# A change to a kernel

A Trainium2 kernel in raw Bass. Each change is traced through the code before it is run; then its result is given, and at the end why.

## The inputs

From the reference program:

~~~python
D_MODEL = 1024
BATCH = 1
SEQ = 1024
DEPTH = 1
DEC_BATCH = 8
DEC_SEQ = 8
PAST_LEN = 1024
PAGE_SIZE = 128
N_HEADS = 16
HEAD_DIM = 64
N_KV_HEADS = 4
GQA_GROUP = N_HEADS // N_KV_HEADS
WINDOW = 128
ATTN_BLOCK = WINDOW
Q_DIM = N_HEADS * HEAD_DIM
KV_DIM = N_KV_HEADS * HEAD_DIM
N_BUCKETS = 32
MAX_EXACT = N_BUCKETS // 2
MAX_DISTANCE = 128
D_CONV = D_MODEL
CONV_WIDTH = 31
N_GROUPS = 4
EXPERTS_PER_GROUP = 8
N_EXPERTS = N_GROUPS * EXPERTS_PER_GROUP
TOP_K = 2
D_EXPERT = 256
MOE_BLOCK = 128
EPS = 1e-6
IN_DIM = 2 * D_CONV + Q_DIM + 2 * KV_DIM + 2 * D_MODEL
SPLITS = [D_CONV, 2 * D_CONV, 2 * D_CONV + Q_DIM, 2 * D_CONV + Q_DIM + KV_DIM,
          2 * D_CONV + Q_DIM + 2 * KV_DIM, 2 * D_CONV + Q_DIM + 2 * KV_DIM + D_MODEL]
kernel_name = "hybrid_conformer_swa_hmoe_step"
_drawn_inputs = setup_inputs
def setup_inputs(seed: int = 0) -> dict:
    key = jax.random.key(seed)
    ks = jax.random.split(key, 28)
    def nrm(k, shape, scale):
        return jax.random.normal(k, shape, jnp.float32) * scale
    return {
        "x_prompt": nrm(ks[0], (BATCH, SEQ, D_MODEL), 1.0),
        "x_sample": nrm(ks[1], (DEC_BATCH, DEC_SEQ, D_MODEL), 1.0),
        "state_conv": nrm(ks[2], (DEC_BATCH, CONV_WIDTH - 1, D_CONV), 0.5),
        "cache_k": nrm(ks[3], (DEC_BATCH, WINDOW, N_KV_HEADS, HEAD_DIM), 1.0),
        "cache_v": nrm(ks[4], (DEC_BATCH, WINDOW, N_KV_HEADS, HEAD_DIM), 1.0),
        "norm_attn_g": 1.0 + nrm(ks[5], (D_MODEL,), 0.05),
        "w_in": nrm(ks[6], (D_MODEL, IN_DIM), D_MODEL ** -0.5),
        "q_norm_g": 1.0 + nrm(ks[7], (HEAD_DIM,), 0.05),
        "k_norm_g": 1.0 + nrm(ks[8], (HEAD_DIM,), 0.05),
        "rel_bias": nrm(ks[9], (N_BUCKETS, N_HEADS), 0.5),
        "attn_sinks": nrm(ks[10], (N_HEADS,), 0.5),
        "w_dw": nrm(ks[11], (CONV_WIDTH, D_CONV), CONV_WIDTH ** -0.5),
        "b_dw": nrm(ks[12], (D_CONV,), 0.02),
        "conv_ln_g": 1.0 + nrm(ks[13], (D_CONV,), 0.05),
        "conv_ln_b": nrm(ks[14], (D_CONV,), 0.02),
        "w_conv_out": nrm(ks[15], (D_CONV, D_MODEL), D_CONV ** -0.5),
        "b_conv_out": nrm(ks[16], (D_MODEL,), 0.02),
        "w_attn_out": nrm(ks[17], (Q_DIM, D_MODEL), Q_DIM ** -0.5),
        "w_out": nrm(ks[18], (D_MODEL, D_MODEL), D_MODEL ** -0.5),
        "norm_ffn_g": 1.0 + nrm(ks[19], (D_MODEL,), 0.05),
        "w_grp": nrm(ks[20], (D_MODEL, N_GROUPS), D_MODEL ** -0.5),
        "b_grp": nrm(ks[21], (N_GROUPS,), 0.01),
        "w_router": nrm(ks[22], (D_MODEL, N_EXPERTS), D_MODEL ** -0.5),
        "b_router": nrm(ks[23], (N_EXPERTS,), 0.01),
        "w_gate": nrm(ks[24], (N_EXPERTS, D_MODEL, D_EXPERT), D_MODEL ** -0.5),
        "w_up": nrm(ks[25], (N_EXPERTS, D_MODEL, D_EXPERT), D_MODEL ** -0.5),
        "w_down": nrm(ks[26], (N_EXPERTS, D_EXPERT, D_MODEL), D_EXPERT ** -0.5),
    }
def setup_inputs(seed=0):
    import zlib
    import numpy as np
    out = dict(_drawn_inputs(seed))
    spreads = {}
    factors = {'q_norm_g': 2.931,
     'attn_sinks': 7.774,
     'conv_ln_b': 3.376,
     'b_grp': 23.667,
     'b_router': 2.704}
    for name, (base, spread) in spreads.items():
        noise = np.random.default_rng([zlib.crc32(name.encode()), seed]).standard_normal(out[name].shape)
        drawn = base * np.exp(spread * noise) if base else spread * noise
        out[name] = jnp.asarray(drawn.astype(out[name].dtype))
    for name, factor in factors.items():
        out[name] = (out[name] * factor).astype(out[name].dtype)
    return out
~~~

## The kernel

This version passes the check below. Parts that the changes do not touch are left out, as marked.

~~~python
from contextlib import ExitStack
import numpy as np
import concourse.bass as bass
from concourse import mybir
F32 = mybir.dt.float32
F16 = mybir.dt.float16
I32 = mybir.dt.int32
U32 = mybir.dt.uint32
ALU = mybir.AluOpType
ACT = mybir.ActivationFunctionType
AX = mybir.AxisListType
ds = bass.ds
P = 128
D = 1024
KC = D // P
SEQ = 1024
NSEQ, DSEQ = 8, 8
T = SEQ + NSEQ * DSEQ
NT = SEQ // P
TT = NT + 1
TP = TT * P
THIRD = 364
TM = 3 * THIRD
TS = NSEQ * DSEQ
HS = TS // 2
SU = 8
HD, NH, NKV = 64, 16, 4
GQ = NH // NKV
KVW = NKV * HD
QKVW = D + 2 * KVW
WIN = 128
SW = WIN + HS
NB = 32
RW = 383
COPIES = 32
TAPS = 31
HIST = TAPS - 1
SLEN = HIST + DSEQ
GLU_W = HIST + SEQ + NSEQ * SLEN
COL_A, COL_B, COL_Q, COL_GA, COL_GB = 0, D, 2 * D, 2 * D + QKVW, 3 * D + QKVW
IN_DIM = 4 * D + QKVW
NG, EPG = 4, 8
# ... lines 43 to 48 stand in the diff
RP = 8 + NE
EPS = 1e-6
NEG = -1.0e30
S_X, S_W, S_H = 64.0, 128.0, 32.0
UNSCALE = 1.0 / (S_X * S_W)
class OnChip:
    pass
def mm3(pe, out, stat, mov, start, stop):
    pe.matmul(out, stat[0], mov[0], start=start, stop=False)
    pe.matmul(out, stat[0], mov[1], start=False, stop=False)
    return pe.matmul(out, stat[1], mov[0], start=False, stop=stop)
def rows_on_partitions(ap, count, width):
    return bass.AP(tensor=ap.tensor, offset=ap.offset, ap=[[0, count], [1, width]])
def high_weights(g):
    return g.big[:, 0:KC * QKVW // 2].bitcast(F16).rearrange("p (k n) -> p k n", k=KC)
def attention_phase(nc, sem, g, A):
    with ExitStack() as c:
        def sb(name, shape, dt):
            return c.enter_context(nc.sbuf_tensor(name, shape, dt))
        def ps(name, shape, dt):
            return c.enter_context(nc.psum_tensor(name, shape, dt))
        w_h, w_l = high_weights(g), g.w_qkv_l
        lent_h, lent_l = (buf[:].rearrange("p k n -> p (k n)").bitcast(F32) for buf in (g.oT_h, g.oT_l))
        x_in = lent_h[:, 0:4 * D].rearrange("p (a n) -> p a n", a=4)
        xg = lent_l[:, 0:2 * D].rearrange("p (a n) -> p a n", a=2)
# ... lines 74 to 122 left out
        w_high, w_low, sum_done, mean_done, rstd_done, xg_done, xT_done, x_high, xT_free = (
            sem("n_" + n) for n in ("w_high", "w_low", "sum", "mean", "rstd", "xg", "xT", "high", "xT_free"))
# ... lines 125 to 201 left out
        def _(pool):
# ... lines 203 to 218 left out
            for i0 in range(0, P, COPIES):
                pool.dma_start(bias[i0:i0 + COPIES],
                               bass.AP(tensor=A["dist_dram"].tensor, offset=P - 1 - i0,
# ... lines 222 to 230 left out
            for b4 in range(4):
                for r in range(GQ):
                    row = (b4 * GQ + r) * DSEQ
                    for own, first, count in ((0, 0, WIN), (1, WIN + b4 * DSEQ, DSEQ)):
                        pool.dma_start(g.s_bias[row:row + DSEQ, :, first:first + count],
                                       bass.AP(tensor=A["dist_dram"].tensor, offset=r * RW + P - 1 + own * WIN,
                                               ap=[[NH * RW - 1, DSEQ], [GQ * RW, NKV], [1, count]])).then_inc(sbias_ld, 16)
                    pool.dma_start(g.s_nsink[row:row + DSEQ, :],
                                   bass.AP(tensor=A["attn_sinks"].tensor, offset=r,
                                           ap=[[0, DSEQ], [GQ, NKV]]),
                                   allow_slow_non_contiguous=True).then_inc(ssnk_ld, 16)
            with pool.Fori(2, TT) as t:
# ... lines 243 to 246 left out
        def _(act):
# ... lines 248 to 255 left out
            def x_turned(t):
                act.wait_ge(xT_done, t + 1)
# ... lines 258 to 274 left out
            def split_qkv(t):
# ... lines 276 to 279 left out
                for half in range(2):
                    r = slice(half * HD, (half + 1) * HD)
# ... lines 282 to 352 left out
            with act.Fori(1, NT - 1) as t:
# ... lines 354 to 357 left out
        def _(dve):
# ... lines 359 to 361 left out
            dve.tensor_tensor(by_dist[:], psP[0:NH, 0:RW], mask[:], ALU.add).then_inc(dist_done, 1)
            def x_scale(t):
                dve.wait_ge(sum_done, t + 1)
                dve.tensor_scalar(x_ms[:, t:t + 1], x_ss[:, t:t + 1], 1.0 / D, EPS, ALU.mult, ALU.add).then_inc(mean_done, 1)
                dve.wait_ge(rstd_done, t + 1)
                dve.scalar_tensor_tensor(xg[:, t % 2], x_in[:, t % 4], x_rstd[:, t:t + 1], x_gain,
# ... lines 368 to 376 left out
            def mean_squares(t):
                dve.wait_ge(sq_done, t + 1)
                dve.tensor_reduce(ss[:], sq[:].rearrange("p (h d) -> p h d", d=HD), AX.X, ALU.add).then_inc(ss_done, 1)
                dve.wait_ge(ss_done, t + 1)
                dve.tensor_scalar(ms[:], ss[:], 1.0 / HD, EPS, ALU.mult, ALU.add).then_inc(ms_done, 1)
# ... lines 382 to 399 left out
            def split_qkv(t):
# ... lines 401 to 404 left out
                for half in range(2):
                    r = slice(half * HD, (half + 1) * HD)
# ... lines 407 to 411 left out
            def logits(t, grp, lo):
                n, s = 4 * t + grp, grp % 2
                dve.wait_ge(s_done, n + 1)
                dve.scalar_tensor_tensor(prob[:, s, :, lo:], psS[:, s, :, lo:], 1.0 / (S_X * S_X * 8.0),
                                         bias[:, grp * GQ:(grp + 1) * GQ, lo:], op0=ALU.mult,
                                         op1=ALU.add).then_inc(s_free, 1)
# ... lines 418 to 425 left out
            def denominator(t, grp):
# ... lines 427 to 429 left out
                dve.tensor_tensor(dent[:, s], den[:, s], esk[:, s], ALU.add).then_inc(dent_done, 1)
# ... lines 431 to 474 left out
            dve.memset(g.oT_h[:, :, T:TP], 0.0).then_inc(setup_done, 1)
            dve.memset(g.oT_l[:, :, T:TP], 0.0).then_inc(setup_done, 1)
# ... lines 477 to 507 left out
            with dve.Fori(1, NT) as t:
# ... lines 509 to 514 left out
        def _(pe):
# ... lines 516 to 519 left out
            def x_turn(t):
# ... lines 521 to 523 left out
                for k in range(KC):
                    last = pe.transpose(psT[:, k, :], xg[:, t % 2, k * P:(k + 1) * P], g.ident[:])
                last.then_inc(xT_done, 1)
            def early_pieces(t, pair):
                pe.wait_ge(w_low, 2 * pair + 2)
                for nb in range(3):
                    cols = slice(nb * 512, (nb + 1) * 512)
# ... lines 531 to 535 left out
            def half_piece(t, nb, half):
                if half == 0:
                    pe.wait_ge(proj_free, 3 * t + nb)
                cols = slice(nb * 512, (nb + 1) * 512)
# ... lines 540 to 653 left out
            with pe.Fori(1, NT - 1) as t:
# ... lines 655 to 661 left out
def conv_phase(nc, sem, g, A):
    with ExitStack() as c:
        def sb(name, shape, dt):
            return c.enter_context(nc.sbuf_tensor(name, shape, dt))
# ... lines 666 to 724 left out
        def sample_oT(buf, r):
            rows = slice((r % 2) * HD, (r % 2 + 1) * HD)
            return buf[rows, :, SEQ:SEQ + TS].rearrange("d (a g e) n -> d a g e n", a=2, e=2)[:, :, :, r // 2]
# ... lines 728 to 760 left out
        def _(sp):
# ... lines 762 to 765 left out
            sp.sem_inc(w_ld, 16 * W32)
            with sp.Fori(W32, NP) as n:
# ... lines 768 to 771 left out
        def _(pool):
            pool.wait_ge(setup, 1)
            with pool.Fori(0, KC) as k:
# ... lines 775 to 791 left out
        def _(act):
# ... lines 793 to 803 left out
            def first_taps(k, p):
                act.wait_ge(glu_done, 2 * k + 1)
                act.wait_ge(even_done, k)
                act.sem_inc(taps_go, 1)
# ... lines 808 to 811 left out
                act.sem_inc(taps_go, 1)
                act.activation(y_odd, glu[:, p, 1:1 + SEQ], ACT.Copy,
                               scale=taps[:, ds(k, 1), 1:2].rearrange("p a b -> p (a b)")).then_inc(odd_done, 1)
            def sample_taps(k, p):
                act.wait_ge(glu_done, 2 * k + 2)
                act.sem_inc(taps_go, 1)
# ... lines 818 to 903 left out
            with act.Fori(1, KC // 2) as u:
# ... lines 905 to 944 left out
        def _(dve):
            dve.memset(glu[:, :, 0:HIST], 0.0).then_inc(setup, 1)
            dve.memset(ones[:], 1.0 / D).then_inc(setup, 1)
            dve.sem_inc(w_low, W32 - 1)
            dve.sem_inc(glu_free, 2)
# ... lines 950 to 954 left out
            def gated(i):
                dve.wait_ge(ex_mm, 2 * i + 2)
                dve.wait_ge(gb_out, i + 1)
                dve.scalar_tensor_tensor(thirds(gate_b[:]), thirds(gate_b[:]), 1.0, psa[:, :, 0:THIRD], op0=ALU.add,
                                         op1=ALU.mult).then_inc(v_out, 1)
            def chunk(k, p):
# ... lines 961 to 963 left out
                dve.scalar_tensor_tensor(glu[:, p, HIST:HIST + SEQ], th[:, 0:SEQ], 1.0, a_s[:, 0:SEQ],
                                         op0=ALU.add, op1=ALU.mult).then_inc(glu_done, 1)
                seqs = glu[:, p, HIST + SEQ:].rearrange("p (b n) -> p b n", b=NSEQ)
                dve.scalar_tensor_tensor(seqs[:, :, HIST:], th[:, SEQ:T].rearrange("p (b i) -> p b i", b=NSEQ), 1.0,
                                         a_s[:, SEQ:T].rearrange("p (b i) -> p b i", b=NSEQ),
                                         op0=ALU.add, op1=ALU.mult).then_inc(glu_done, 1)
            def sample_operands():
                for a in range(2):
                    rows = slice(a * HD, (a + 1) * HD)
                    dve.wait_ge(s_q_high, a + 1)
                    dve.scalar_tensor_tensor(s_qT_l[rows], ps_q[:, a], g.gq64[0:HD, 0:1], s_qT_h[rows],
                                             op0=ALU.mult, op1=ALU.subtract).then_inc(s_q_low, 1)
                dve.wait_ge(s_kn_high, 2)
                for a in range(2):
                    rows = slice(a * HD, (a + 1) * HD)
                    dve.scalar_tensor_tensor(s_kn_l[rows], ps_k[:, a], S_X, s_kn_h[rows],
# ... lines 980 to 989 left out
            def sample_softmax():
                for grp in range(NKV):
                    dve.wait_ge(s_mm, grp + 1)
                    dve.scalar_tensor_tensor(s_p[:, 2 * grp:2 * grp + 2], ps_s[:, grp % 2], 1.0 / (S_X * S_X * 8.0),
                                             g.s_bias[:, grp:grp + 1].to_broadcast([P, 2, SW]),
                                             op0=ALU.mult, op1=ALU.add).then_inc(s_logit, 1)
# ... lines 996 to 1006 left out
                dve.memset(y[:, :, T:TM], 0.0).then_inc(setup, 1)
# ... lines 1008 to 1010 left out
                dve.tensor_tensor(s_st[:, 5], s_st[:, 3], s_st[:, 4], ALU.add).then_inc(s_stat, 1)
# ... lines 1012 to 1036 left out
            def conv(k, p, u, first=False):
                seqs = glu[:, p, HIST + SEQ:].rearrange("p (b n) -> p b n", b=NSEQ)
                y_p = row(y, k)[:, 0:SEQ]
                y_s = row(y, k)[:, SEQ:T]
# ... lines 1041 to 1043 left out
                for j in range(2, TAPS):
# ... lines 1045 to 1048 left out
                    dve.scalar_tensor_tensor(y_j, glu[:, p, j:j + SEQ], tap, y_j, op0=ALU.mult,
                                             op1=ALU.add).then_inc(tap_done, 1)
# ... lines 1051 to 1061 left out
                dve.tensor_reduce(y_s, prods, AX.X, ALU.add).then_inc(tap_done, 1)
                dve.wait_ge(tap_done, NTAP * k + TAPS - 2)
                dve.tensor_tensor(y_p, y_p, y_odd, ALU.add).then_inc(tap_done, 1)
                dve.wait_ge(tap_done, NTAP * k + NTAP)
                dve.sem_inc(glu_free, 1)
# ... lines 1067 to 1083 left out
            with dve.Fori(1, KC // 2) as u:
# ... lines 1085 to 1101 left out
            dve.tensor_scalar(thirds(var), psb[:, :, 0:THIRD], EPS, None, ALU.add).then_inc(v_done, 1)
# ... lines 1103 to 1109 left out
            dve.tensor_scalar(var, var, -0.5, 1.5, ALU.mult, ALU.add).then_inc(r_done, 1)
# ... lines 1111 to 1113 left out
            def swish_low(k):
                dve.wait_ge(zi, k + 1)
                dve.wait_ge(zt, k + 1)
                dve.scalar_tensor_tensor(row(y, k), slot(work, k), 1.0, slot(work2, k), op0=ALU.add,
# ... lines 1118 to 1139 left out
        def _(pe):
            def product(n, pos, out, done, by_col, some=(0, 1, 2)):
                pe.wait_ge(w_low, n + W32)
                for s in some:
                    cols = slice(s * THIRD, (s + 1) * THIRD)
# ... lines 1145 to 1155 left out
            def half(j):
                return slice(HD * (j // 2), HD * (j // 2) + HD)
# ... lines 1158 to 1165 left out
            def sample_scores():
# ... lines 1167 to 1169 left out
                for grp in range(NKV):
                    r, heads = half(grp), slice(32 * (grp % 2), 32 * (grp % 2) + 32)
# ... lines 1172 to 1196 left out
            def sample_values():
# ... lines 1198 to 1200 left out
                for u in range(SU):
                    grp, h = u // 2, u % 2
                    cols = slice(grp * HD, (grp + 1) * HD)
                    for b4 in range(4):
                        rows = slice(32 * b4, 32 * b4 + 32)
                        mm3(pe, ps_o[rows, u], (s_pT_h[:, u, rows], s_pT_l[:, u, rows]),
                            (s_v_h[:, 4 * h + b4, cols], s_v_l[:, 4 * h + b4, cols]), True, False)
                        last = mm3(pe, ps_o[rows, u], (s_pn_h[:, u, rows], s_pn_l[:, u, rows]),
# ... lines 1209 to 1252 left out
            with pe.Fori(1, KC // 2) as u:
# ... lines 1254 to 1283 left out
def merge_phase(nc, sem, g, A):
    with ExitStack() as c:
        def sb(name, shape, dt):
            return c.enter_context(nc.sbuf_tensor(name, shape, dt))
# ... lines 1288 to 1325 left out
        def _(pool):
            by_chunk = A["gates"].rearrange("(i j) p n -> j p i n", i=2)
            with pool.Fori(0, KC) as j:
# ... lines 1329 to 1337 left out
        def _(act):
            act.sem_inc(out_a, 3)
# ... lines 1340 to 1355 left out
            with act.Fori(0, KC - 2) as j:
# ... lines 1357 to 1360 left out
            with act.Fori(KC - 2, KC) as j:
# ... lines 1362 to 1365 left out
        def _(dve):
            dve.memset(g.mT_h[:, :, TM:TP], 0.0).then_inc(lo, 1)
            dve.memset(g.mT_l[:, :, TM:TP], 0.0).then_inc(lo, 1)
            dve.sem_inc(g_used, 2)
            dve.sem_inc(w_low, 2)
            dve.sem_inc(w_free, 2)
# ... lines 1372 to 1380 left out
            def step(j, s):
# ... lines 1382 to 1384 left out
                dve.scalar_tensor_tensor(slot(u, n), gate_cols(j, 0, s), 1.0, slot(conv, n), op0=ALU.add,
                                         op1=ALU.mult).then_inc(u_done, 1)
                dve.wait_ge(u_done, n + 1)
                dve.scalar_tensor_tensor(slot(m, n), gate_cols(j, 1, s), UNSCALE, slot(u, n), op0=ALU.mult,
                                         op1=ALU.add).then_inc(m_done, 1)
# ... lines 1390 to 1392 left out
            def chunk(j):
# ... lines 1394 to 1397 left out
                dve.sem_inc(g_used, 1)
            with dve.Fori(0, KC - 2) as j:
                low(j)
                chunk(j)
            with dve.Fori(KC - 2, KC) as j:
                chunk(j)
        @block.tensor
        def _(pe):
            with pe.Fori(0, KC) as j:
                with pe.Fori(0, 3) as s:
# ... lines 1408 to 1416 left out
                pe.sem_inc(w_free, 1)
def ffn_phase(nc, sem, g, A):
    with ExitStack() as c:
        def sb(name, shape, dt):
            return c.enter_context(nc.sbuf_tensor(name, shape, dt))
        def ps(name, shape, dt):
            return c.enter_context(nc.psum_tensor(name, shape, dt))
        GU = 2 * DE
        HK = KC // 2
        W_GU, W_DN = KC * GU, 2 * D
        wo_h, wo_l = g.wo_h, g.wo_l
        xnT_f = g.xnT[:].rearrange("p a k n -> p (a k n)").bitcast(F32)
        big_f = g.big[:]
        gu32_a = sb("e_gu32", [P, 2, KC, GU], F32)
        d32_a = sb("e_d32", [P, 2, 2, D], F32)
        gu32 = [gu32_a[:, 0], gu32_a[:, 1]] + [s[:, 0:W_GU].rearrange("p (k n) -> p k n", k=KC) for s in (xnT_f, big_f)]
        d32 = [d32_a[:, 0], d32_a[:, 1]] + [s[:, W_GU:W_GU + W_DN].rearrange("p (k n) -> p k n", k=2)
                                            for s in (xnT_f, big_f)]
        gu = sb("e_gu", [P, 2, 2, KC, GU], F16)
        d = sb("e_d", [P, 2, 2, 2, D], F16)
        gu_h, gu_l, d_h, d_l = gu[:, 0], gu[:, 1], d[:, 0], d[:, 1]
        rest = W_GU + W_DN
        xg = xnT_f[:, rest:rest + 2 * D].rearrange("p (a n) -> p a n", a=2)
        th, sg, hid = (xnT_f[:, rest + 2 * D + i * DE:rest + 2 * D + (i + 1) * DE] for i in range(3))
        hT = xnT_f[:, rest + 2 * D + 3 * DE:rest + 2 * D + 4 * DE].bitcast(F16).rearrange("p (a k n) -> p a k n", a=2, k=2)
        hT_h, hT_l = hT[:, 0], hT[:, 1]
# ... lines 1443 to 1448 stand in the diff
        r_l = sb("o_r_l", [P, KC, RP], F16)
        rb = sb("o_rb", [P, RP], F32)
        hn = sb("o_hn", [P, 2, D], F32)
        y_o = hn
        room = sb("o_room", [P, W_GU + W_DN], F32)
        gu32.append(room[:, 0:W_GU].rearrange("p (k n) -> p k n", k=KC))
        d32.append(room[:, W_GU:].rearrange("p (k n) -> p k n", k=2))
        x_in = room[:, 0:3 * D].rearrange("p (a n) -> p a n", a=3)
        gain = room[:, 3 * D:4 * D]
        hnT_f = room[:, 4 * D:5 * D]
        hnT = hnT_f.bitcast(F16).rearrange("p (a k n) -> p a k n", a=2, k=KC)
        hnT_h, hnT_l = hnT[:, 0], hnT[:, 1]
        small = room[:, 5 * D:]
        lg = small[:, 0:TT * RP].rearrange("p (t n) -> p t n", n=RP)
        oh = small[:, TT * RP:TT * RP + 8 * NE].rearrange("p (k t n) -> p k t n", k=2, n=NE)
        picked = small[:, TT * RP + 8 * NE:TT * RP + 16 * NE].rearrange("p (k t n) -> p k t n", k=2, n=NE)
        em = picked[:, 0].rearrange("p t (g e) -> p t g e", g=NG)
        es = small[:, TT * RP + 16 * NE:TT * RP + 16 * NE + TT * EPG].rearrange("p (t n) -> p t n", n=EPG)
        r32 = hnT_f[:, 0:KC * RP].rearrange("p (k n) -> p k n", k=KC)
        ss = sb("o_ss", [P, 1], F32)
        ms = sb("o_ms", [P, 1], F32)
        rstd = sb("o_rstd", [P, 1], F32)
        iota = sb("r_iota", [P, NE], F32)
        upper = sb("r_upper", [P, P], F32)
# ... lines 1473 to 1476 left out
        gix = sb("r_gix", [P, TT, 8], U32)
# ... lines 1478 to 1481 left out
        eix = sb("r_eix", [P, TT, 8], U32)
# ... lines 1483 to 1491 left out
        base = sb("r_base", [P, 2, TT], F32)
        dest = sb("r_dest", [P, 2, TT], U32)
        pair = sb("r_pair", [P, 2, TT, 2], F32)
        ctl = sb("r_ctl", [1, NBLK + NOV + 1], I32)
        cnt = gain[0:1, 0:5 * NE].rearrange("p (a n) -> p a n", a=5)
        cnt_i = gain[0:1, 5 * NE:6 * NE + 2].bitcast(I32)
        late = gain[0:1, 7 * NE:7 * NE + 4 * NOV].rearrange("p (a n) -> p a n", a=4)
        cmp = hnT_f[0:1, 0:NOV * NE].rearrange("p (b n) -> p b n", b=NOV)
        psH = ps("o_psH", [P, 2, D], F32)
        psT = ps("o_psT", [P, KC, P], F32)
        psM = ps("o_psM", [P, 512], F32)
        psN = ps("o_psN", [P, 512], F32)
        psR = psM[:, 0:TT * NE].rearrange("p (t n) -> p t n", n=NE)
        psC = psH[:, 1, 0:NE]
        psX = psN[:, 0:2 * P].rearrange("p (k n) -> p k n", k=2)
        psL = psN[:, 2 * P:2 * P + RP]
        psG = psH[:, 0].rearrange("p (a n) -> p a n", a=2)
        psY = psH[:, 1]
        r_ld, rb_ld, gain_ld, iota_ld, upper_ld, unused_st = (
            sem("o_" + n) for n in ("r_ld", "rb_ld", "gain_ld", "iota_ld", "upper_ld", "unused_st"))
        x_ld = (sem("o_x_ld0"), sem("o_x_ld1"), sem("o_x_ld2"))
        mm, h_done, sum_done, mean_done, rstd_done, hn_done, hn_st, h_st = (
            sem("o_" + n) for n in ("mm", "h", "sum", "mean", "rstd", "hn", "hn_st", "h_st"))
        T_done, T_high, T_low, l_mm, l_done, r_cut = (
            sem("o_" + n) for n in ("T", "T_high", "T_low", "l_mm", "l", "r_cut"))
        picked_done = sem("r_picked")
# ... lines 1518 to 1523 stand in the diff
        d_ld = tuple(sem("e_d_ld" + n) for n in "abcdx")
        xg_ld = (sem("e_xg_ld0"), sem("e_xg_ld1"))
        y_st = (sem("e_y_st0"), sem("e_y_st1"))
        gu_high, gu_low = (sem("e_gu_high0"), sem("e_gu_high1")), (sem("e_gu_low0"), sem("e_gu_low1"))
        d_high, d_low = sem("e_d_high"), sem("e_d_low")
        xT_done, xT_high, xT_low, gu_mm, th_done, sg_done, hid_done = (
            sem("e_" + n) for n in ("xT", "xT_high", "xT_low", "gu_mm", "th", "sg", "hid"))
        hT_done, hT_high, hT_low, y_mm, y_out = (sem("e_" + n) for n in ("hT", "hT_high", "hT_low", "y_mm", "y_out"))
        idx_done, idx_y_done = sem("e_idx"), sem("e_idx_y")
        block = c.enter_context(nc.Block())
        halves = (slice(0, HK), slice(HK, KC))
        BATCHES = ((0, 4), (4, 7), (7, TT))
        PICKS = (1, 2, 4)
        MARKS = (1, 3, 6)
        def staged(i, v=0):
            if i < 7:
                return ((0, 16), (1, 16), (0, 32), (1, 32), (2, 16), (3, 16), (4, 16))[i]
            f = (i - 7) % 4
            return f, 16 * (v + (i - 7) // 4) + (48 if f < 2 else 32)
        def token(b):
            return pairs.bitcast(U32)[:, ds(b, 1), 0]
        def weight(b):
            return pairs[:, ds(b, 1), 1]
        def rounds(eng):
# ... lines 1548 to 1550 left out
        def _(sp):
# ... lines 1552 to 1556 left out
            def store_h(t):
                sp.wait_ge(h_done, t + 1)
                sp.dma_start(A["y_all"][t * P:(t + 1) * P, :], x_in[:, t % 3]).then_inc(h_st, 16)
# ... lines 1560 to 1566 left out
                    sp.wait_ge(d_low, used)
                sp.dma_start(d32[f], A["w_dn"][b].rearrange("p (k n) -> p k n", k=2)).then_inc(d_ld[f], 16)
            load_x(0)
            sp.dma_start(r32, A["w_rt"]).then_inc(r_ld, 16)
            sp.dma_start(gain, rows_on_partitions(A["norm_ffn_g"], P, D)).then_inc(gain_ld, 16)
            load_x(1)
            sp.dma_start(rb[:], rows_on_partitions(A["b_rt"], P, RP)).then_inc(rb_ld, 16)
            load_x(2)
            sp.dma_start(iota[:], A["c_iota"]).then_inc(iota_ld, 16)
            sp.dma_start(upper[:], A["c_upper"]).then_inc(upper_ld, 16)
            sp.dma_start(A["pair_dram"].rearrange("(p n) a -> p (n a)", p=P), A["c_unused"]).then_inc(unused_st, 16)
            load_expert(0, 0, 0)
            load_expert(1, 1, 0)
            for t in range(TT):
                store_h(t)
                if t + 3 < TT:
                    load_x(t + 3)
                if t == 4:
                    load_expert(2, 0, 1)
                if t == 6:
                    load_expert(3, 1, 2)
            sp.wait_ge(mm, TT)
            load_expert(4, 2, 0)
            load_expert(5, 3, 0)
            by_column = A["pair_dram"].rearrange("(p n) a -> n p a", p=P)
# ... lines 1592 to 1597 stand in the diff
                col = sp.value_load(ctl[0:1, NBLK + i:NBLK + i + 1], min_val=0, max_val=NCOL - 1)
                sp.dma_start(pairs[:, NE + 2 * i + 1], by_column[ds(col, 1)].rearrange("n p a -> (n p) a")).then_inc(late_ld, 16)
            sp.wait_ge(h_st, 16 * TT)
            sp.wait_ge(l_mm, TT)
            load_expert(6, 4, 0)
            for b in range(7, 12):
                load_expert(b, (b - 7) % 4, b - 3 if b > 10 else b - 4)
            def load_any(b, f):
                e = sp.value_load(ctl[0:1, ds(b, 1)], min_val=0, max_val=NE - 1)
                for half in range(2):
                    sp.wait_ge(gu_low[half], b - 3)
                    sp.dma_start(gu32[f][:, halves[half]].rearrange("p k n -> p (k n)"),
                                 A[("w_gu0", "w_gu1")[half]][ds(e, 1)].rearrange("a p n -> (a p) n")).then_inc(gu_ld[f][half], 16)
                sp.wait_ge(d_low, b - 3)
                sp.dma_start(d32[f].rearrange("p k n -> p (k n)"),
                             A["w_dn"][ds(e, 1)].rearrange("a p n -> (a p) n")).then_inc(d_ld[f], 16)
            with sp.Fori(1, few) as v:
                for q in range(4):
                    load_any(4 * v + 8 + q, (q + 1) % 4)
        @block.gpsimd
        def _(pool):
            def root(t):
                pool.wait_ge(mean_done, t + 1)
                pool.wait_ge(hn_done, t)
                pool.tensor_tensor(rstd[:], ms[:], g.neg_half[:, 0:1], ALU.pow).then_inc(rstd_done, 1)
            def store_hn(t):
                pool.wait_ge(hn_done, t + 1)
                pool.wait_ge(hn_st, 16 * t)
                pool.dma_start(A["hn_dram"][t * P:(t + 1) * P, :], hn[:, t % 2]).then_inc(hn_st, 16)
            def scatter_pairs(n):
                pool.wait_ge(slots_done, n + 1)
                for t in range(*BATCHES[n]):
                    rows = P if t < NT else TS
                    for k in range(2):
# ... lines 1632 to 1651 stand in the diff
                pool.sem_inc(scatter_go, 1)
# ... lines 1653 to 1658 stand in the diff
            pool.wait_ge(unused_st, 16)
            for t in range(TT):
                root(t)
                store_hn(t)
                if t == 6:
                    scatter_pairs(0)
            scatter_pairs(1)
            scatter_pairs(2)
            pool.wait_ge(hn_st, 16 * TT)
# ... lines 1668 to 1695 stand in the diff
            def turned(t):
                act.wait_ge(T_done, t + 1)
                act.wait_ge(l_mm, t)
                act.activation(hnT_h, psT[:], ACT.Copy, scale=S_X).then_inc(T_high, 1)
            def squares(t):
                act.wait_ge(h_done, t + 1)
                act.wait_ge(mean_done, t)
                if t > 1:
                    act.wait_ge(hn_st, 16 * (t - 1))
                act.activation(hn[:, t % 2], x_in[:, t % 3], ACT.Square, accum_out=ss[:]).then_inc(sum_done, 1)
            def exps(n):
                a, b = BATCHES[n]
                act.wait_ge(gexp, PICKS[n])
                act.activation(gex[:, a:b], gex[:, a:b], ACT.Exp).then_inc(gexp_out, 1)
                act.wait_ge(eexp, PICKS[n])
                act.activation(ratio[:, a:b], ratio[:, a:b], ACT.Exp).then_inc(eexp_out, 1)
            def cut(load, p, half):
                f, need = load
                act.wait_ge(gu_ld[f][half], need)
                act.activation(gu_h[:, p, halves[half]], gu32[f][:, halves[half]], ACT.Copy,
                               scale=S_W).then_inc(gu_high[half], 1)
            def cut_down(load, p):
                f, need = load
                act.wait_ge(d_ld[f], need)
                act.activation(d_h[:, p], d32[f], ACT.Copy, scale=S_W).then_inc(d_high, 1)
            def rows(b, p):
                act.wait_ge(xT_done, b + 1)
                act.activation(xT_h[:, p], psT[:], ACT.Copy, scale=S_X).then_inc(xT_high, 1)
            def gate(b, p):
                act.wait_ge(gu_mm, b + 1)
                act.wait_ge(sg_done, b)
                act.activation(th, psG[:, p, 0:DE], ACT.Tanh, scale=0.5 * UNSCALE).then_inc(th_done, 1)
            def hidden(b):
                act.wait_ge(hT_done, b + 1)
                act.wait_ge(y_mm, b)
                act.activation(hT_h, psX, ACT.Copy, scale=0.5 * UNSCALE * UNSCALE * S_H).then_inc(hT_high, 1)
# ... lines 1732 to 1738 stand in the diff
                gate(b, p)
                cut(staged(i + 2, v), p, 0)
                if not first or p:
                    result(b - 1, 1 - p, u if p else u - 1, first)
                rows(b + 2, p)
                hidden(b)
                cut(staged(i + 2, v), p, 1)
                if not first or p:
                    cut_down(staged(i + 1, v), 1 - p)
            act.wait_ge(r_ld, 16)
            act.activation(r_h[:], r32, ACT.Copy, scale=S_W).then_inc(r_cut, 1)
            for t in range(TT):
                if t:
                    turned(t - 1)
                squares(t)
                if t == 1:
                    cut(staged(0), 0, 0)
                    cut(staged(0), 0, 1)
                if t == 2:
                    cut_down(staged(0), 0)
                    cut(staged(1), 1, 0)
                if t == 3:
                    cut(staged(1), 1, 1)
                    cut_down(staged(1), 1)
# ... lines 1763 to 1768 left out
            rows(0, 0)
            rows(1, 1)
            for i in range(6):
                body(i, i, 0, i // 2, i < 2)
            few = rounds(act)
            with act.Fori(0, few) as v:
                for i in range(6, 10):
                    body(4 * v + i, i, v, 2 * v + i // 2)
            b, u = 4 * few + 6, 2 * few + 3
# ... lines 1778 to 1780 left out
            cut_down(staged(7, few), 1)
# ... lines 1782 to 1786 left out
        def _(dve):
# ... lines 1788 to 1792 left out
            def residual(t):
                dve.wait_ge(mm, t + 1)
                dve.wait_ge(x_ld[t % 3], 16 * (t // 3 + 1))
                dve.scalar_tensor_tensor(x_in[:, t % 3], psH[:, t % 2], UNSCALE, x_in[:, t % 3], op0=ALU.mult,
                                         op1=ALU.add).then_inc(h_done, 1)
            def mean(t):
                dve.wait_ge(sum_done, t + 1)
                dve.tensor_scalar(ms[:], ss[:], 1.0 / D, EPS, ALU.mult, ALU.add).then_inc(mean_done, 1)
# ... lines 1801 to 1807 left out
            def logits(t):
                dve.wait_ge(l_mm, t + 1)
                dve.scalar_tensor_tensor(lg[:, t], psL, UNSCALE, rb[:], op0=ALU.mult, op1=ALU.add).then_inc(l_done, 1)
            def pick(a, b):
# ... lines 1812 to 1822 left out
                done(dve.tensor_tensor(goh[:, a:b], iota[:, 0:NG].unsqueeze(1).to_broadcast([P, w, NG]),
# ... lines 1824 to 1826 left out
                done(dve.tensor_reduce(es[:, a:b], em[:, 0:w].rearrange("p t g e -> p t e g"), AX.X, ALU.add))
# ... lines 1828 to 1834 left out
            def mark(a, b):
                w, o = b - a, 3 if a == 7 else 0
                done(dve.tensor_copy(eid[:, :, a:b], eix[:, a:b, 0:2].rearrange("p t k -> p k t")))
                done(dve.scalar_tensor_tensor(eid[:, :, a:b], eid[:, :, a:b], float(NG),
                                              gi[:, a:b].unsqueeze(1).to_broadcast([P, 2, w]), op0=ALU.mult, op1=ALU.add))
                for k in range(2):
                    last = dve.tensor_tensor(oh[:, k, o:o + w], iota[:, 0:NE].unsqueeze(1).to_broadcast([P, w, NE]),
                                             eid[:, k, a:b].unsqueeze(2).to_broadcast([P, w, NE]), ALU.is_equal)
                done(last)
                last = dve.tensor_tensor(both[:, a:b], oh[:, 0, o:o + w], oh[:, 1, o:o + w], ALU.add)
# ... lines 1845 to 1848 left out
            def sum_before(n):
                b = BATCHES[n][0]
                dve.wait_ge(both_done, MARKS[n - 1])
                done(dve.tensor_reduce(prior_f[:], both[:, 0:b].rearrange("p t e -> p e t"), AX.X, ALU.add))
                dve.tensor_copy(prior[:, n - 1], prior_f[:]).then_inc(both_done, 1)
            def shares(n):
                a, b = BATCHES[n]
                dve.wait_ge(gexp_out, n + 1)
                done(dve.tensor_reduce(den[:, 0, a:b], gex[:, a:b], AX.X, ALU.add))
                dve.wait_ge(eexp_out, n + 1)
                done(dve.scalar_tensor_tensor(den[:, 1, a:b], ratio[:, a:b], 1.0, den[:, 0, a:b], op0=ALU.add,
# ... lines 1860 to 1865 left out
            def slots(n):
# ... lines 1867 to 1878 left out
                done(dve.tensor_reduce(rank[:, :, a:b], picked[:, :, 0:w], AX.X, ALU.add))
                done(dve.tensor_copy(rank_i[:, :, a:b], rank[:, :, a:b]))
                done(dve.tensor_scalar(level[:, :, a:b], rank_i[:, :, a:b], 7, None, ALU.arith_shift_right))
                done(dve.scalar_tensor_tensor(base[:, :, a:b], level[:, :, a:b], float(NE - P * NCOL), eid[:, :, a:b],
                                              op0=ALU.mult, op1=ALU.add))
                dve.scalar_tensor_tensor(dest[:, :, a:b], rank[:, :, a:b], float(NCOL), base[:, :, a:b], op0=ALU.mult,
                                         op1=ALU.add).then_inc(slots_done, 1)
            def control():
# ... lines 1887 to 1889 left out
                done(dve.tensor_scalar(cnt_i[:, 0:NE], psC[0:1], 1.0, float(BLK - 1), ALU.max, ALU.add))
# ... lines 1891 to 1893 left out
                done(dve.tensor_tensor_scan(cnt[:, 1], one[:], cnt[:, 0], 0.0, ALU.mult, ALU.add))
                done(dve.tensor_tensor(cnt[:, 2], cnt[:, 1], cnt[:, 0], ALU.subtract))
                which = iota[0:1, 0:NOV]
                done(dve.tensor_tensor(cmp, cnt[:, 1].unsqueeze(1).to_broadcast([1, NOV, NE]),
                                       which.unsqueeze(2).to_broadcast([1, NOV, NE]), ALU.is_le))
                done(dve.tensor_reduce(late[:, 0], cmp, AX.X, ALU.add))
                done(dve.tensor_tensor(cmp, iota[0:1].unsqueeze(1).to_broadcast([1, NOV, NE]),
                                       late[:, 0].unsqueeze(2).to_broadcast([1, NOV, NE]), ALU.is_equal))
                done(dve.tensor_tensor(cmp, cmp, cnt[:, 2].unsqueeze(1).to_broadcast([1, NOV, NE]), ALU.mult))
                done(dve.tensor_reduce(late[:, 1], cmp, AX.X, ALU.add))
                done(dve.tensor_tensor(late[:, 1], which, late[:, 1], ALU.subtract))
                done(dve.scalar_tensor_tensor(late[:, 1], late[:, 1], float(NE), late[:, 0], op0=ALU.mult, op1=ALU.add))
                done(dve.tensor_scalar(late[:, 1], late[:, 1], float(NE), float(NCOL - 1), ALU.add, ALU.min))
                done(dve.tensor_scalar(late[:, 0], late[:, 0], float(NE - 1), None, ALU.min))
                dve.tensor_copy(ctl[:, 0:NE], iota[0:1])
# ... lines 1909 to 1911 left out
                done(dve.tensor_scalar(cnt_i[:, NE:NE + 1], cnt[:, 1, NE - 1:NE], 13.0, None, ALU.add))
# ... lines 1913 to 1922 left out
            def rows(b, p):
# ... lines 1924 to 1926 left out
            def gate(b, p):
                dve.wait_ge(th_done, b + 1)
                dve.scalar_tensor_tensor(sg, th, 1.0, psG[:, p, 0:DE], op0=ALU.add, op1=ALU.mult).then_inc(sg_done, 1)
# ... lines 1930 to 1936 left out
            def body(b, i, first=False):
# ... lines 1938 to 1940 left out
                rows(b + 2, p)
# ... lines 1942 to 1993 left out
            dve.memset(xg, 0.0).then_inc(xg_zero, 1)
            control()
            rows(0, 0)
            rows(1, 1)
            for i in range(6):
                body(i, i, i == 0)
            few = rounds(dve)
            with dve.Fori(0, few) as v:
                for i in range(6, 10):
                    body(4 * v + i, i)
            b = 4 * few + 6
# ... lines 2005 to 2010 left out
        def _(pe):
            def quarter(t, i):
                cols = slice(i // 2 * 512, (i // 2 + 1) * 512)
# ... lines 2014 to 2021 left out
                for k in range(KC):
                    last = pe.transpose(psT[:, k, :], hn[:, t % 2, k * P:(k + 1) * P], g.ident[:])
                last.then_inc(T_done, 1)
            def route(t):
                pe.wait_ge(T_low, t + 1)
                pe.wait_ge(l_done, t)
                for k in range(KC):
                    last = mm3(pe, psL, (hnT_h[:, k, :], hnT_l[:, k, :]), (r_h[:, k, :], r_l[:, k, :]), k == 0,
                               k == KC - 1)
                last.then_inc(l_mm, 1)
            def ranks(n):
                a, b = BATCHES[n]
                pe.wait_ge(both_done, MARKS[n])
                for t in range(a, b):
                    if n:
                        pe.matmul(psR[:, t], ones[:], prior[:, n - 1], start=True, stop=False)
                    for s in range(a, t):
                        pe.matmul(psR[:, t], ones[:], both[:, s], start=s == 0, stop=False)
                    last = pe.matmul(psR[:, t], upper_h[:], both[:, t], start=t == 0, stop=True)
                last.then_inc(rank_mm, 1)
            def totals():
                a, b = BATCHES[-1]
                pe.matmul(psC, ones[:], prior[:, 1], start=True, stop=False)
                for s in range(a, b):
# ... lines 2046 to 2052 stand in the diff
                last.then_inc(xT_done, 1)
            def gate_up(b, p, first=False):
                pe.wait_ge(gu_low[0], b + 1)
                pe.wait_ge(gu_low[1], b + 1)
                pe.wait_ge(xT_low, b + 1)
                if not first:
                    pe.wait_ge(hid_done, b - 1)
                for k in range(KC):
                    last = mm3(pe, psG[:, p], (xT_h[:, p, k, :], xT_l[:, p, k, :]),
                               (gu_h[:, p, k], gu_l[:, p, k]), k == 0, k == KC - 1)
                last.then_inc(gu_mm, 1)
            def turn_hidden(b):
                pe.wait_ge(hid_done, b + 1)
                pe.wait_ge(hT_low, b)
                for k in range(2):
                    last = pe.transpose(psX[:, k, :], hid[:, k * P:(k + 1) * P], g.ident[:])
                last.then_inc(hT_done, 1)
            def down(b, p):
                pe.wait_ge(d_low, b + 1)
                pe.wait_ge(hT_low, b + 1)
                pe.wait_ge(y_out, b)
                for n in range(2):
                    cols = slice(n * 512, (n + 1) * 512)
                    for k in range(2):
                        last = mm3(pe, psY[:, cols], (hT_h[:, k, :], hT_l[:, k, :]),
# ... lines 2078 to 2110 left out
            few = rounds(pe)
            with pe.Fori(0, few + 1) as v:
# ... lines 2113 to 2118 left out
            b = 4 * few + 6
# ... lines 2120 to 2126 left out
def program(nc, arrays, debug=None):
    A = dict(arrays)
    A["dist_dram"] = nc.dram_tensor("dist_dram", [COPIES * NH, RW], F32).ap()
    A["gates"] = nc.dram_tensor("gates", [2 * KC, P, TM], F32).ap()
    A["hn_dram"] = nc.dram_tensor("hn_dram", [TP, D], F32).ap()
    A["pair_dram"] = nc.dram_tensor("pair_dram", [P * NCOL, 2], F32).ap()
    g = OnChip()
    with ExitStack() as c:
        def sb(name, shape, dt, ctx=c):
            return ctx.enter_context(nc.sbuf_tensor(name, shape, dt))
        held = []
        def sem(name):
            held.append(nc.alloc_semaphore(name=name))
            return held[-1]
# ... lines 2141 to 2184 left out
def unused_slots():
    pairs = np.zeros((P * NCOL, 2), np.float32)
    pairs[:, 0] = np.full(P * NCOL, T, np.uint32).view(np.float32)
    return pairs.reshape(P, -1)
def layout(x_prompt, x_sample, state_conv, cache_k, cache_v, norm_attn_g, w_in, q_norm_g, k_norm_g, rel_bias,
# ... lines 2190 to 2194 left out
    x_all[SEQ:T] = x_sample.reshape(TS, D)
    def chunks(w):
        return w.reshape(KC, P, -1, P).transpose(2, 1, 0, 3).reshape(-1, P, KC * P)
    def by_channel(v):
        return v.reshape(KC, P).T
# ... lines 2200 to 2213 left out
    return {k: np.ascontiguousarray(v) for k, v in {
# ... lines 2215 to 2219 left out
        "stateT": state_conv.transpose(2, 0, 1), "tapsT": w_dw.T.reshape(KC, P, TAPS).transpose(1, 0, 2),
# ... lines 2221 to 2229 left out
OUTPUTS = {"y_all": (TP, D), "sc_prompt": (D, HIST), "ck_prompt": (WIN, KVW), "cv_prompt": (WIN, KVW),
           "sc_sample": (D, NSEQ, HIST), "ck_sample": (NSEQ, WIN, KVW), "cv_sample": (NSEQ, WIN, KVW)}
def kernel(**inputs):
# ... lines 2233 to 2241 left out
    y = r["y_all"]
    kv = (WIN, NKV, HD)
    return (y[0:SEQ].reshape(1, SEQ, D), y[SEQ:T].reshape(NSEQ, DSEQ, D), r["sc_prompt"].T.reshape(1, HIST, D),
# ... lines 2245 to 2247 left out
~~~

## The check

Each version is built for the chip and then run in the instruction-level simulator with its race detector on. The run must end, and the outputs must be finite and agree with the reference within bounds. A version can fail by a data race, a semaphore race, a deadlock, NaN or inf, wrong values, a read of memory that it has not written, or a refusal by the build. The simulator fills memory that was never written with NaN and refuses most reads of bytes that still belong to an earlier tile. The race detector takes semaphore waits and drains, with what follows from them, as order. Queue order serves between TensorE's matmuls and transposes, except in the row-tile case below; on another engine it does not order a compute instruction's write after an earlier compute instruction's read, whatever the distance. It also counts as data races, when nothing orders them, two engines on one PSUM bank and 32-partition quadrant, reads included; two matmuls from different row tiles of one tiling mode into one bank and quadrant; and two Pool instructions in which different Q7 cores both read or both write the same 16 partitions, the cores being counted from each operand's start partition. A wait on an engine's compute instruction covers its earlier compute instructions. Most reads of SBUF or PSUM bytes last written under another tensor's name are refused, padding included.

## Change 1, to the kernel above

~~~diff
--- before.py
+++ after.py
@@ -43,6 +43,7 @@
 NE = NG * EPG
 DE = 256
 BLK = 128
+LOW = 96
 NOV = 16
 NBLK = NE + 2 * NOV
 NCOL = (T + BLK - 1) // BLK * NE + 1
@@ -1443,6 +1444,8 @@
         xT = big_f[:, rest:rest + 2 * D].bitcast(F16).rearrange("p (b a k n) -> p b a k n", b=2, a=2, k=KC)
         xT_h, xT_l = xT[:, 0], xT[:, 1]
         pairs = big_f[:, rest + 2 * D:rest + 2 * D + 2 * NBLK].rearrange("p (b a) -> p b a", a=2)
+        pairs_up = sb("e_pairs_up", [BLK - LOW, NE, 2], F32)
+        nobody = sb("e_nobody", [BLK - LOW, 1], U32)
         idx = sb("e_idx", [P, 2], U32)
         idx_y = sb("e_idx_y", [P, 2], U32)
         r_h = sb("o_r_h", [P, KC, RP], F16)
@@ -1518,6 +1521,7 @@
         step, gexp, gexp_out, eexp, eexp_out, both_done, rank_mm, slots_done, toks, scat, ctl_done = (
             sem("r_" + n) for n in ("step", "gexp", "gexp_out", "eexp", "eexp_out", "both", "rank_mm", "slots", "toks",
                                     "scat", "ctl"))
+        up_ld, nobody_done = sem("e_up_ld"), sem("e_nobody")
         pairs_ld, late_ld, xg_zero, all_out = sem("e_pairs_ld"), sem("e_late_ld"), sem("e_xg_zero"), sem("e_all_out")
         gather_go, scatter_go = sem("e_gather_go"), sem("e_scatter_go")
         gu_ld = tuple((sem("e_gu_ld0" + n), sem("e_gu_ld1" + n)) for n in "abcdx")
@@ -1592,6 +1596,7 @@
             sp.dma_start(pairs[:, NE:].rearrange("p b a -> p (b a)"), A["c_unused"][:, 0:4 * NOV]).then_inc(late_ld, 16)
             sp.wait_ge(scat, 16 * 2 * TT)
             sp.dma_start(pairs[:, 0:NE], A["pair_dram"].rearrange("(p n) a -> p n a", p=P)[:, 0:NE]).then_inc(pairs_ld, 16)
+            sp.dma_start(pairs_up[:], A["pair_dram"].rearrange("(p n) a -> p n a", p=P)[LOW:BLK, 0:NE]).then_inc(up_ld, 16)
             few = rounds(sp)
             sp.wait_ge(late_ld, 16)
             for i in range(NOV):
@@ -1632,20 +1637,43 @@
                         pool.indirect_dma_start(out=A["pair_dram"],
                                                 out_offset=bass.IndirectOffsetOnAxis(ap=dest[0:rows, k, t:t + 1], axis=0),
                                                 in_=pair[0:rows, k, t, :], in_offset=None).then_inc(scat, 16)
-            def gather(b, p, u, first=False):
-                if not first:
-                    pool.wait_ge(xg_ld[p], 16 * u)
+            def own_tokens(b):
+                return ((slice(0, LOW), pairs.bitcast(U32)[0:LOW, b, 0:1]),
+                        (slice(LOW, BLK), pairs_up[:].bitcast(U32)[:, b, 0:1]))
+            def gather_own(b):
+                p, u = b % 2, b // 2
+                if b > 1:
+                    pool.wait_ge(xg_ld[p], 32 * u)
+                    pool.wait_ge(xT_done, b - 1)
+                for rows, tokens in own_tokens(b):
+                    pool.indirect_dma_start(out=xg[rows, p], out_offset=None, in_=A["hn_dram"],
+                                            in_offset=bass.IndirectOffsetOnAxis(ap=tokens, axis=0),
+                                            bounds_check=T - 1, oob_is_err=False).then_inc(xg_ld[p], 16)
+            def scatter_own(b):
+                p, u = b % 2, b // 2
+                if b > 1:
+                    pool.wait_ge(y_st[p], 32 * u)
+                pool.wait_ge(y_out, b + 1)
+                for rows, tokens in own_tokens(b):
+                    pool.indirect_dma_start(out=A["y_all"], out_offset=bass.IndirectOffsetOnAxis(ap=tokens, axis=0),
+                                            in_=y_o[rows, p], in_offset=None, compute_op=ALU.add,
+                                            bounds_check=T - 1, oob_is_err=False).then_inc(y_st[p], 16)
+            def gather(b, p, u):
+                pool.wait_ge(xg_ld[p], 32 * u)
                 pool.tensor_copy(idx[:, p:p + 1], token(b)).then_inc(idx_done, 1)
                 pool.wait_ge(idx_done, b + 1)
-                if not first:
-                    pool.wait_ge(xT_done, b - 1)
+                pool.wait_ge(xT_done, b - 1)
                 pool.sem_inc(gather_go, 1)
                 pool.indirect_dma_start(out=xg[:, p], out_offset=None, in_=A["hn_dram"],
                                         in_offset=bass.IndirectOffsetOnAxis(ap=idx[:, p:p + 1], axis=0),
                                         bounds_check=T - 1, oob_is_err=False).then_inc(xg_ld[p], 16)
-            def scatter(b, p, u, first=False):
-                if not first:
-                    pool.wait_ge(y_st[p], 16 * u)
+                pool.wait_ge(xg_ld[p], 32 * u + 16)
+                pool.sem_inc(gather_go, 1)
+                pool.indirect_dma_start(out=xg[LOW:BLK, p], out_offset=None, in_=A["hn_dram"],
+                                        in_offset=bass.IndirectOffsetOnAxis(ap=nobody[:, 0:1], axis=0),
+                                        bounds_check=T - 1, oob_is_err=False).then_inc(xg_ld[p], 16)
+            def scatter(b, p, u):
+                pool.wait_ge(y_st[p], 32 * u)
                 pool.tensor_copy(idx_y[:, p:p + 1], token(b)).then_inc(idx_y_done, 1)
                 pool.wait_ge(idx_y_done, b + 1)
                 pool.wait_ge(y_out, b + 1)
@@ -1653,6 +1681,12 @@
                 pool.indirect_dma_start(out=A["y_all"],
                                         out_offset=bass.IndirectOffsetOnAxis(ap=idx_y[:, p:p + 1], axis=0),
                                         in_=y_o[:, p], in_offset=None, compute_op=ALU.add,
+                                        bounds_check=T - 1, oob_is_err=False).then_inc(y_st[p], 16)
+                pool.wait_ge(y_st[p], 32 * u + 16)
+                pool.sem_inc(scatter_go, 1)
+                pool.indirect_dma_start(out=A["y_all"],
+                                        out_offset=bass.IndirectOffsetOnAxis(ap=nobody[:, 0:1], axis=0),
+                                        in_=y_o[LOW:BLK, p], in_offset=None, compute_op=ALU.add,
                                         bounds_check=T - 1, oob_is_err=False).then_inc(y_st[p], 16)
             pool.iota(pair[:].bitcast(U32)[:, :, :, 0], [[0, 2], [P, TT]], base=0, channel_multiplier=1).then_inc(toks, 1)
             pool.wait_ge(toks, 1)
@@ -1668,28 +1702,32 @@
             pool.wait_ge(h_st, 16 * TT)
             pool.wait_ge(xg_zero, 1)
             pool.wait_ge(pairs_ld, 16)
-            gather(0, 0, 0, True)
-            gather(1, 1, 0, True)
-            gather(2, 0, 1)
-            gather(3, 1, 1)
-            gather(4, 0, 2)
-            gather(5, 1, 2)
-            scatter(0, 0, 0, True)
-            gather(6, 0, 3)
-            scatter(1, 1, 0, True)
-            gather(7, 1, 3)
-            scatter(2, 0, 1)
+            pool.wait_ge(up_ld, 16)
+            for b in range(6):
+                gather_own(b)
+            scatter_own(0)
+            gather_own(6)
+            scatter_own(1)
+            gather_own(7)
+            scatter_own(2)
+            for b in range(8, NE):
+                gather_own(b)
+                scatter_own(b - 5)
+            pool.iota(nobody[:], [[0, 1]], base=T, channel_multiplier=0).then_inc(nobody_done, 1)
+            pool.sem_inc(idx_done, NE)
+            pool.sem_inc(idx_y_done, NE - 5)
             few = rounds(pool)
+            pool.wait_ge(nobody_done, 1)
             pool.wait_ge(late_ld, 16 * NOV + 16)
-            with pool.Fori(0, few) as v:
+            with pool.Fori(NE // 4 - 2, few) as v:
                 for q in range(4):
                     gather(4 * v + 8 + q, q % 2, 2 * v + 4 + q // 2)
                     scatter(4 * v + 3 + q, (q + 1) % 2, 2 * v + (q + 3) // 2)
             for q in range(5):
                 scatter(4 * few + 3 + q, (q + 1) % 2, 2 * few + (q + 3) // 2)
-            pool.wait_ge(y_st[0], 32 * few + 64)
+            pool.wait_ge(y_st[0], 64 * few + 128)
             pool.sem_inc(all_out, 1)
-            pool.wait_ge(y_st[1], 32 * few + 64)
+            pool.wait_ge(y_st[1], 64 * few + 128)
             pool.sem_inc(all_out, 1)
         @block.scalar
         def _(act):
@@ -1732,7 +1770,7 @@
             def result(b, p, u, first=False):
                 act.wait_ge(y_mm, b + 1)
                 if not first:
-                    act.wait_ge(y_st[p], 16 * u)
+                    act.wait_ge(y_st[p], 32 * u)
                 act.activation(y_o[:, p], psY, ACT.Copy, scale=weight(b)).then_inc(y_out, 1)
             def body(b, i, v, u, first=False):
                 p = i % 2
@@ -2046,7 +2084,7 @@
                     last = pe.matmul(psC, ones[:], both[:, s], start=False, stop=s == b - 1)
                 last.then_inc(rank_mm, 1)
             def turn(b, p, u):
-                pe.wait_ge(xg_ld[p], 16 * u + 16)
+                pe.wait_ge(xg_ld[p], 32 * u + 32)
                 pe.wait_ge(xT_low, b)
                 for k in range(KC):
                     last = pe.transpose(psT[:, k, :], xg[:, p, k * P:(k + 1) * P], g.ident[:])
~~~

### Trace

1. Hunks in order.
 - `LOW = 96` is a new constant.
 - `pairs_up` ([32, 32, 2] F32) and `nobody` ([32, 1] U32) are new SBUF tensors.
 - `up_ld` and `nobody_done` are new semaphores.
 - SP gains one load, `pairs_up` from `pair_dram`.
 - Pool's gather and scatter split into `gather_own`/`scatter_own` (two indirect DMAs each, 96 + 32 rows, static tokens) and the loop forms (a full DMA plus one with `nobody`).
 - Pool's prologue now gathers all 32 own blocks. The loop starts at `NE // 4 - 2`. The final waits become `64 * few + 128`.
 - ScalarE's `result` waits `32 * u`, and TensorE's `turn` waits `32 * u + 32`.

2. Space and semaphores. `pairs_up` takes 32*2*4 = 256 bytes per partition and `nobody` takes 4. The allocations of `g` are left out, so no total can be formed. The growth is about 260 bytes. Two semaphores join a set whose full count is not printed either. Both remain a small open risk of refusal.

3. The new SP load. The source `[LOW:BLK, 0:NE]` of the `(p n) a` view is [32, 32, 2], the same shape as `pairs_up`. The writers of `pair_dram` are the unused fill and the scatters. SP waits `scat` at `16 * 2 * TT` just before, and Pool waited `unused_st` before its first scatter, so all writes have landed. Pool waits `up_ld` at 16 before `gather_own(0)`. The bytes are read under the name `pairs_up`, which wrote them. This closes.

4. Do the tokens match the rows? `dest = rank * NCOL + level * (NE - P * NCOL) + eid` puts a pair at row `rank % 128`, column `level * NE + eid`. Row r of column b is partition r of `pairs[:, b]`. Rows 96 to 127 go to partitions 0 to 31 of `pairs_up`. The output is `xg[96:128, p]` and the scatter source is `y_o[96:128, p]`, so element i of the offsets belongs to row 96 + i. The offset shapes are [96, 1] and [32, 1], and both start at partition 0. The data operand starts at 96, which is a DMA access and not an engine lane access. `dest[0:rows, k, t:t + 1]` is likewise a direct static offset slice. The Trainium skill does not say that offsets must share partitions with the data.

5. Gather counts. For b = 0, 1 there is no wait and 32 is added to `xg_ld[p]`. For b = 2, u = 1: wait 32, wait `xT_done` at 1, so block 0 was transposed before `xg[:, 0]` is overwritten. For b = 31, u = 15: wait 480, and odd blocks 1 to 29 give 15 * 32 = 480. TensorE's `turn` waits `32 * u + 32`, which is 32 for block 0.
 Can one half plus a later block's half meet that count? Block b + 2 issues only after Pool's own wait for 32 * (u + 1), so no. The skill page on DMA (why a DMA increments by 16) warns that intermediate counts say nothing about which bytes have landed. Here every wait of the own blocks is for the sum of both DMAs.

6. The two gather halves write disjoint partitions. Rows with token T = 1088 exceed `T - 1` and keep what `dve.memset(xg, 0.0)` or an earlier block left, which is finite. Pool waits `xg_zero` first. `hn_dram` is covered by the `hn_st` wait.

7. Scatter counts. For b = 0: wait `y_out` at 1. For b = 2: wait `y_st[0]` at 32. For b = 26: u = 13, wait 416, and evens 0 to 24 give 13 * 32 = 416. ScalarE's `result(b)` waits `32 * u` with u = b // 2, so both halves of block b - 2 have read `y_o[:, p]` before it is rewritten. The weights still come from `pairs`, which is unchanged.

8. Can two accumulating scatters in flight touch one row of `y_all`? The DMA page warns that an accumulate loses another write that lands in between. Within a block, the halves hold distinct ranks of one expert, and a token occurs once per expert, so the rows are disjoint. Padding rows are out of bounds. Across blocks b - 1 and b, `eid` is the pick times `NG` plus the group, so neighbours belong to different groups, and a token has one group. Blocks b - 2 and older are waited for: same parity by `y_st[p]`, and block b - 3 by the wait that `scatter_own(b - 1)` made on the other semaphore. Block b - 4, the same group, is therefore finished. Late blocks sit at `NE + 2 * i + 1`, two apart, so each waits for the one before. The split keeps this scheme.

9. Entry to the loop. After `range(8, NE)`, gathers 0 to 31 and scatters 0 to 26 are issued. The first v is 32 // 4 - 2 = 6. `gather(32, 0, 16)` waits 512, and evens 0 to 30 give 16 * 32 = 512. `scatter(27, 1, 13)` waits 416, and odds 1 to 25 give 13 * 32. `idx_done` is raised by 32, the copy makes 33, and `gather(32)` waits 33. `idx_y_done` is raised by 27, the copy makes 28, and `scatter(27)` waits 28. Neither count can be met without the copy.

10. Is `few` ever below 6? `max(count, 1) + 127` gives at least one block per expert, and the scan compared against `which` counts the extra ones. The `+ 13.0` is followed by left-out lines. Total blocks are 4 * few + 8, so covering 32 own blocks needs few >= 6. That fits half of (extra + 13), which gives 6 for extra 0 and 14 for 16 extras, and 14 gives 64 = `NBLK`. With few = 6 the Pool loop runs zero trips. The printed lines do not show how `Fori` treats equal bounds, which is a residual risk. The tail then scatters 27 to 31.

11. Loop bodies. In `gather(b)`, the full DMA brings the count to 32u + 16, Pool waits that, then the `nobody` DMA adds 16. All its offsets are T, so nothing is fetched. The overlap on `xg[LOW:BLK, p]` is ordered by that wait, and TensorE waits 32u + 32. The scatter does the same. The `idx` column for b is rewritten only after `xg_ld[p]` reached 32u, so the DMA of b - 2 has finished reading it. `idx_y` is the same with `y_st[p]`.

12. `nobody` is written by `pool.iota` with base T and multiplier 0, and Pool waits `nobody_done` at 1 before the loop and before the tail. Its operand starts at partition 0. Apart from the `nobody` DMAs, which come after that wait, it touches no other Pool instruction's bytes.

13. Final counts. Each parity has 2 * few + 4 blocks, times 32, giving 64 * few + 128. That matches both waits, including the tail blocks.

14. Deadlock? `gather_own(8)` needs `xT_done` 7, and TensorE reaches it with gathers up to 6, `scatter_own(0)` and `xT_low`. `scatter_own(3)` follows `gather_own(8)`, the same interleaving as the removed loop's `gather(8)`, `scatter(3)`. `rounds(pool)` and the `late_ld` wait come later than before, and nothing in Pool's prologue needs a late block. SP's `late_ld` loads depend on `ctl` and scatters already done. No cycle appears.

15. Weighing. No failure follows from the printed lines. The riskiest new access is the pair of unordered accumulating scatters of one block into `y_all`; it closes on distinct tokens per expert together with `bounds_check=T - 1`. The remaining doubts are the zero-trip loop, the unseen space and semaphore totals, and offsets at other partitions than the data. The forecast is a pass.

Verdict before the run: it passes the check (chance of passing: 77 in 100).

### Result

The version deadlocked.

~~~text
DeadlockException: Deadlock detected!
simulate(): machine quiescent with 5 timeline(s) still parked — deadlock:
  The program has branches, so an instruction said to be still to come may never run.
  Core 0: PL is stuck at I-9041 (EventSemaphore, just before kernel.py:1667): e_xT (Sem168) is 32 and must be >= 33. Everything found on this core that adds to it has run; PE I-11462 (Matmult, kernel.py:2090) is the last in program order.
  Core 0: PE is stuck at I-11598 (EventSemaphore, just after kernel.py:60): barrier_Pool_Activation_PE_DVE_SP_release (Sem97) is 0 and must be >= 1. PL I-11605 (EventSemaphore) would add 4, but comes 94 instructions after I-9041, where PL is stuck.
  Core 0: DVE is stuck at I-11600 (EventSemaphore, just after kernel.py:1973): barrier_Pool_Activation_PE_DVE_SP_release (Sem97) is 0 and must be >= 1. PL I-11605 (EventSemaphore) would add 4, but comes 94 instructions after I-9041, where PL is stuck.
  Core 0: ACT is stuck at I-12029 (FusedRegOps, just before kernel.py:1774): e_y_st1 (Sem161) is 448 and must be >= 480. PL I-8963 (DMACopy, kernel.py:1681) adds 16 on each pass of its loop, and PL is stuck in that loop at I-9041; 9 more instructions would add to it.
  Core 0: SP is stuck at I-11602 (EventSemaphore): barrier_Pool_Activation_PE_DVE_SP_release (Sem97) is 0 and must be >= 1. PL I-11605 (EventSemaphore) would add 4, but comes 94 instructions after I-9041, where PL is stuck.
~~~

## Trying a fix

Step 10 left this open while taking zero trips. Pool waits for `e_xT` 33, which is `xT_done` at `b - 1` for `gather(34, 0, 17)`, so the loop body is running with v = 6. TensorE has finished at 32 turns; with 4 * few + 8 blocks that gives few = 6. So `pool.Fori(NE // 4 - 2, few)`, with equal bounds, entered its body. It passed gathers 32 and 33 and scatters 27 and 28, then waited for a turn that never comes. ScalarE's `e_y_st1` 480 needs `scatter(29)`, behind Pool; the barrier waits follow. The change's start of 6 set it off. A repair must guarantee at least one real trip. Leaving four own blocks to the loop does so when few >= 6; both preset counts must shrink with them.

~~~diff
--- before.py
+++ after.py
@@ -1711,14 +1711,14 @@
             gather_own(7)
             scatter_own(2)
-            for b in range(8, NE):
+            for b in range(8, NE - 4):
                 gather_own(b)
                 scatter_own(b - 5)
             pool.iota(nobody[:], [[0, 1]], base=T, channel_multiplier=0).then_inc(nobody_done, 1)
-            pool.sem_inc(idx_done, NE)
-            pool.sem_inc(idx_y_done, NE - 5)
+            pool.sem_inc(idx_done, NE - 4)
+            pool.sem_inc(idx_y_done, NE - 9)
             few = rounds(pool)
             pool.wait_ge(nobody_done, 1)
             pool.wait_ge(late_ld, 16 * NOV + 16)
-            with pool.Fori(NE // 4 - 2, few) as v:
+            with pool.Fori(NE // 4 - 3, few) as v:
                 for q in range(4):
                     gather(4 * v + 8 + q, q % 2, 2 * v + 4 + q // 2)
~~~

With few = 6 the loop runs once, v = 5: gathers 28 to 31, scatters 23 to 26, then the tail does 27 to 31. `gather(28)` waits 448 = 14 * 32 and `idx_done` 29 = 28 + 1; `scatter(23)` waits 352 = 11 * 32 and `idx_y_done` 24 = 23 + 1. Full columns of `pairs` serve these blocks. The loop form already ran in part. A fault after the old stopping point remains possible but unlikely. Chance of passing: 88 in 100.

The patched version passed the check.

The run confirms that the stall is gone with a first trip at v = 5; the patched version was not run on a chip. The patch cures the fault and puts gathers 28 to 31 and scatters 23 to 26 back into the loop form. "must guarantee at least one real trip" is too strong: a branch round an empty loop would also do. That `few` is at least 6 rests partly on left-out lines. The other printed loops bounded by `few` start low enough.

## Why change 1 failed

The deciding rule comes from the first run: with equal bounds the body of `Fori` was still entered. A loop tested at its end is the likely form. Before the change, `pool.Fori(0, few)` was protected because `few` of at least 6 never made it empty.

On a chip (not run) the same emitted program would likely hang; the Trainium skill's page on debugging hangs lists unsatisfiable semaphore waits as a cause.

The trace in hindsight. Step 10 reached the place and let it go. It derived `few >= 6` and said "With few = 6 the Pool loop runs zero trips", then called equal bounds "a residual risk". Zero trips was an assumption.

The printed code allowed the test: take one trip at v = 6 and hold each wait of the body against what TensorE supplies for 32 blocks.

Step 14, "No cycle appears", fails for `few = 6`, since it checked only the own blocks and never an unwanted trip. Steps 9 and 13 have correct arithmetic, but step 13's final count is never reached here. Step 15 ranked the two scatters of a block as the riskiest access, above the loop bound that failed. The patched version keeps those scatters for the own blocks that stay peeled, and it passed.

To carry over. When blocks are peeled off the front of a `Fori` with a runtime bound, compare the new start with the smallest value that bound can take. If the bound can be as low as the start or lower, trace one trip of the body and see whether its waits can be met and whether its effects do harm.
